# A change to a kernel

A Trainium2 kernel in raw Bass. Each change is traced through the code before it is run; then its result is given, and at the end why.

## The inputs

From the reference program:

~~~python
D_MODEL = 1024
BATCH = 1
SEQ = 512
DEPTH = 2
N_MIX_HEADS = 16
HEAD_DIM = D_MODEL // N_MIX_HEADS
N_HEADS_DIL = 6
DILATED_PAIRS = ((128, 1), (512, 4), (2048, 16))
N_HEADS_DIFF = 4
DIFF_QK_DIM = HEAD_DIM // 2
N_HEADS_SB = 6
D_MIX = (N_HEADS_DIL + N_HEADS_DIFF + N_HEADS_SB) * HEAD_DIM
IN_SIZES = (N_HEADS_DIL * HEAD_DIM,) * 3 + (N_HEADS_DIFF * 2 * DIFF_QK_DIM,) * 2 + (N_HEADS_DIFF * HEAD_DIM,) + (N_HEADS_SB * HEAD_DIM,) * 3
D_IN = sum(IN_SIZES)
D_FF = 2816
Q_BLOCK = 128
NORM_EPS = 1e-6
N_NORMS = 6
D_MIX_2 = D_MODEL
HG_WIDTH = D_MIX_2 // 2
HG_HEAD_DIM = 128
HG_HEADS = HG_WIDTH // HG_HEAD_DIM
HG_CHUNK = 64
NSA_WIDTH = D_MIX_2 - HG_WIDTH
NSA_HEAD_DIM = 64
NSA_HEADS = NSA_WIDTH // NSA_HEAD_DIM
NSA_KV_GROUPS = 2
NSA_HPG = NSA_HEADS // NSA_KV_GROUPS
CMP_BLOCK = 32
CMP_STRIDE = 16
CMP_HIDDEN = 128
SLC_BLOCK = 64
SLC_TOPK = 16
SLC_LOCAL = 2
WINDOW = 512
Q_BLOCK_2 = 64
N_BUCKETS = 32
MAX_DISTANCE = 128
ALPHA = (2.0 * DEPTH) ** 0.25
def setup_inputs(seed=0):
    out = dict(first_inputs(seed))
    for name, value in second_inputs(seed + 1).items():
        if name != "x":
            out[name + "_2"] = value
    return out
def setup_inputs(seed=0):
    import zlib
    import numpy as np
    out = dict(_drawn_inputs(seed))
    spreads = {}
    factors = {'diff_subln_gain': 3.321,
     'hg_lb_param_2': 4.544,
     'hg_norm_w_2': 8.0,
     'cmp_pos_k_2': 64.0,
     'cmp_pos_v_2': 47.011,
     'rel_bias_2': 8.0}
    for name, (base, spread) in spreads.items():
        noise = np.random.default_rng([zlib.crc32(name.encode()), seed]).standard_normal(out[name].shape)
        drawn = base * np.exp(spread * noise) if base else spread * noise
        out[name] = __import__('jax').numpy.asarray(drawn.astype(out[name].dtype))
    for name, factor in factors.items():
        out[name] = (out[name] * factor).astype(out[name].dtype)
    return out
~~~

## The kernel

This version passes the check below. Parts that the changes do not touch are left out, as marked.

~~~python
from contextlib import ExitStack
import math
import numpy as np
import concourse.bass as bass
from concourse import mybir
F32 = mybir.dt.float32
F32R = mybir.dt.float32r
BF16 = mybir.dt.bfloat16
ALU = mybir.AluOpType
ACT = mybir.ActivationFunctionType
AX_X = mybir.AxisListType.X
P = 128
S = 512
NT = S // P
D = 1024
KD = D // P
FF = 2816
KF = FF // P
DEPTH = 2
NSLOT = 2
WIDE = KD * P
# ... lines 22 to 29 left out
DH = 64
# ... lines 31 to 34 left out
NSA = 8
# ... lines 36 to 50 left out
def build(nc, t):
    ctx = ExitStack()
    with ctx:
        bank = [ctx.enter_context(nc.psum_tensor(f"bank{i}", [P, 512], F32)) for i in range(8)]
# ... lines 55 to 59 left out
        xT = at("xT", 0, [P, KD, S])
        yT = at("yT", 4096, [P, KD, S])
        hH = at("hH", 8192, [P, KD, S], F32R)
        hL = at("hL", 12288, [P, KD, S], F32R)
        ring = at("ring", 16384, [P, NSLOT, WIDE])
# ... lines 65 to 68 left out
        mats = at("mats", 26112, [P, 7, P])
        matsb = at("matsb", 27008, [P, 2, P], BF16)
        M = 27136
        guH = at("guH", M, [P, KF, S], F32R)
# ... lines 73 to 80 left out
        MW = ((nc.sbuf_usable_end - base) // 4 - M - S) // 16 * 16
# ... lines 82 to 84 left out
        acc = at("acc", M + MW, [P, S])[:, :]
        mix = at("mix", M, [P, MW])
        projT = mix[:, 0:16 * S].rearrange("p (c s) -> p c s", c=16)
        nsem = {}
        def sem(name):
            nsem[name] = ctx.enter_context(nc.semaphore(name))
            return nsem[name]
        slot_in = [sem(f"slot_in{i}") for i in range(NSLOT)]
        w_hi = sem("w_hi")
        w_lo = sem("w_lo")
        slots_done = sem("slots_done")
# ... lines 96 to 98 left out
        xsq_ready = sem("xsq_ready")
        xsq_summed = sem("xsq_summed")
        acc_steps = sem("acc_steps")
        stat_ready = sem("stat_ready")
        g_scaled = sem("g_scaled")
        h_hi = sem("h_hi")
# ... lines 105 to 107 left out
        g_free = sem("g_free")
        span_in = sem("span_in")
        silu_ready = sem("silu_ready")
        sq_ready = sem("sq_ready")
        sq_used = sem("sq_used")
# ... lines 113 to 115 left out
        x_ready = sem("x_ready")
        h_ready = sem("h_ready")
        par_in = sem("par_in")
# ... lines 119 to 121 left out
        x_in = [sem(f"x_in{i}") for i in range(4)]
        bias_out = ctx.enter_context(nc.semaphore("bias_out"))
# ... lines 124 to 149 left out
        y_done = sem("y_done")
# ... lines 151 to 154 left out
        c_ready = sem("c_ready")
# ... lines 156 to 161 stand in the diff
        c_sum = sem("c_sum")
        e_ready = sem("e_ready")
        e_sq = sem("e_sq")
        v_ready = sem("v_ready")
        var_ready = sem("var_ready")
        sub_ready = sem("sub_ready")
        w_in1 = sem("w_in1")
# ... lines 169 to 203 left out
        sq = sc.take(2 * S).rearrange("p (b s) -> p b s", b=2)
        lnv = sc.take(S)
        rs = sc.take(S)
        tmp = sc.take(2 * S).rearrange("p (b s) -> p b s", b=2)
        gnext = small[:, 344:352]
# ... lines 209 to 211 left out
        onesD, blk64, negL, ident, negones = (mats[:, i, :] for i in (MEAN, HEAD_MEAN, NEG_FROM, IDENT, NEG1))
        def slot_sem(eng, n, i=0, per=0):
            eng.wait_ge(slot_in[n % NSLOT], i * (16 * per // NSLOT) + 16 * (n // NSLOT + 1))
        def landed(eng, n, i=0, per=0):
            eng.wait_ge(w_lo, i * per + (n + 1))
        spares = set()
        ahead = set()
        by_vector = set()
        placed = {}
# ... lines 221 to 225 left out
        def parts_of(n, per=0):
            if per == 0 and n in spares:
                return spareH[:, :], spareL[:, :]
            if per == 0 and n in placed:
                return placed[n][0:2]
            if per == 0 and n in ahead:
                return aheadH[:, :], aheadL[:, :]
            return wH[:, n % NSLOT, :], wL[:, n % NSLOT, :]
        def product(eng, out, n, c0, c1, hi, lo, first, last, per=0):
# ... lines 235 to 238 left out
        def load(eng, n, src, width, i=0, per=0):
# ... lines 240 to 242 left out
        def stream(eng, layer, arr, first, count, n0, width):
            def src(k):
                return arr[bass.ds(layer, 1), bass.ds(k, 1), :, 0:width].rearrange("a b p n -> (a b p) n")
            loops = count // NSLOT
            if loops:
                with eng.Fori(0, loops) as i:
                    for k in range(NSLOT):
                        load(eng, n0 + k, src(i * NSLOT + (first + k)), width, i, NSLOT)
            for k in range(loops * NSLOT, count):
                load(eng, n0 + k, src(first + k), width)
# ... lines 253 to 258 left out
        def hi(eng, n, width=WIDE, i=0, per=0):
            if n >= total_slots[0]:
                return
            slot_sem(eng, n, i, per)
            if per:
                eng.wait_ge(slots_done, i * per + (n - NSLOT + 1))
            elif n in placed:
                eng.wait_ge(slots_done, placed[n][2])
            elif n not in spares and n not in ahead and buffer_before(n) >= 0:
                eng.wait_ge(slots_done, buffer_before(n) + 1)
            eng.activation(parts_of(n, per)[0][:, 0:width], ring[:, n % NSLOT, 0:width], ACT.Copy).then_inc(w_hi, 1)
        def lo(eng, n, width=WIDE, i=0, per=0):
            if n >= total_slots[0] or per == 0 and n in by_vector:
                return
            if per == 0 and n - 1 in by_vector:
                eng.wait_ge(w_lo, n)
            eng.wait_ge(w_hi, i * per + (n + 1))
# ... lines 276 to 282 stand in the diff
        def los(eng, a, b):
            for n in range(a, b):
                lo(eng, n, width(n))
        def add_squares(eng, r, m, i=0, per=0):
            eng.wait_ge(sq_ready, i * per + (8 * r + m + 1))
            if m == 0:
                eng.tensor_copy(acc, sq[:, 0, :]).then_inc(sq_used, 1)
                return
            if m == KD - 1:
                eng.wait_ge(stat_ready, 2 * r + 2)
                eng.sem_inc(sq_used, 1)
                return
            eng.wait_ge(sq_used, i * per + (8 * r + m + 2))
            eng.tensor_tensor(acc, acc, sq[:, m % 2, :], ALU.add).then_inc(sq_used, 1)
        def sum_x_squares(eng, p):
            eng.wait_ge(xsq_ready, 8 * p + 8)
            eng.tensor_tensor(yT[:, 0:4, :], yT[:, 0:4, :], yT[:, 4:8, :], ALU.add).then_inc(xsq_part, 1)
            eng.wait_ge(xsq_part, 2 * p + 1)
# ... lines 301 to 312 stand in the diff
                for tile in range(NT):
                    eng.matmul(bank[3][:, tile:tile + 1], acc[:, tile * P:(tile + 1) * P],
                               onesD[:, 0:1], start=True, stop=True, skip_group_check=True)
            eng.matmul(bank[6][:, :], onesD, acc, start=True, stop=True).then_inc(stat_ready, 1)
        def act_root(eng, q, eps, on=6):
            if on == 6:
                eng.wait_ge(stat_ready, q + 1)
            else:
                eng.wait_ge(sq_used, 8 * q + 8 + 2)
# ... lines 322 to 343 stand in the diff
                eng.tensor_tensor(hL[:, m, :], xT[:, m, :], hH[:, m, :], ALU.subtract).then_inc(h_ready, 1)
            else:
                eng.scalar_tensor_tensor(hL[:, m, :], xT[:, m, :], gains[:, m:m + 1], hH[:, m, :],
                                         ALU.mult, ALU.subtract).then_inc(h_ready, 1)
# ... lines 348 to 356 left out
        def vector_lo(eng, n):
            eng.wait_ge(w_hi, n + 1)
            eng.wait_ge(w_lo, n)
# ... lines 360 to 365 stand in the diff
                if m < KD:
                    moved(eng, n, m, b)
                if m + 1 < KD:
# ... lines 369 to 375 stand in the diff
                two = [(bank[b][:, :], *(v[:, kc * P:(kc + 1) * P] for v in parts_of(n + u)))
                       for u, b in enumerate(banks)]
                eng.wait_ge(h_hi, h0 + kc + 1)
                for out, a, b in two:
                    eng.matmul(out, a, hH[:, kc, :], start=(kc == 0), stop=False, skip_group_check=True)
                    eng.matmul(out, b, hH[:, kc, :], start=False, stop=False, skip_group_check=True)
                eng.wait_ge(h_ready, h0 + kc + 1)
                for out, a, b in two:
                    mm = eng.matmul(out, a, hL[:, kc, :], start=False, stop=(kc == KD - 1), skip_group_check=True)
# ... lines 385 to 390 stand in the diff
# ... lines 391 to 449 left out
        def pe_ffn(eng, c, n0, h0, free, stat=None, norm=None, halves=None):
            def slot(i, k, u, per=0, banks=None):
                n = n0 + 2 * k + u
                landed(eng, n, i, 4)
                out = bank[k + 2 * u if banks is None else banks[u]]
                for kc in range(KD):
# ... lines 456 to 466 stand in the diff
                for u in range(2):
                    slot(1, 0, u, 4, THIRD_BANKS)
                eng.wait_ge(g_scaled, KF * c + 2)
# ... lines 470 to 517 left out
        def act_y(eng, r, n1, per_tile, m, i=0, per=0):
# ... lines 519 to 521 left out
        def dve_y(eng, r, m, i=0, per=0):
            add_squares(eng, r, m, i, per)
            dst = yT[:, m, :] if per == 0 else yT[:, bass.ds(i * per + m, 1), :].rearrange("p a s -> p (a s)")
            eng.tensor_copy(dst, bank[4 + m % 2][:, :]).then_inc(y_done, 1)
        def dve_ys(eng, r, halves=False):
            dve_y(eng, r, 0)
            with eng.Fori(0, 3) as i:
# ... lines 529 to 535 stand in the diff
                eng.wait_ge(*((half_sq, 1), (sq_ready, 8 * r + 8))[t])
                eng.tensor_copy(yT[:, KD - 1, at], bank[HALF_BANKS[t]][:, at]).then_inc((half_kept, y_done)[t], 1)
# ... lines 538 to 569 left out
# ... lines 570 to 576 stand in the diff
                    eng.wait_ge(slots_done, i * 4 + (n0 + 2 * k + 1))
                    src = bank[k][:, :]
                else:
# ... lines 580 to 588 stand in the diff
                act_root(eng, stat, EPS_RMS)
# ... lines 590 to 601 left out
            with eng.Fori(1 if stat is None else 2, KF // 2) as i:
                for k in range(2):
                    silu(k, i)
                    hi(eng, n0 + 2 * k + 2, WIDE, i, 4)
# ... lines 606 to 612 stand in the diff
                    lo(eng, n0 + 2 + k, WIDE, i, 4)
# ... lines 614 to 616 left out
        def act_leave_halves(eng, n_last, n, r, q, gains):
            def squares(t):
# ... lines 619 to 626 left out
            def high(t, m):
                at = HALVES[t]
                eng.wait_ge(*((half_x, m + 1), (x_ready, m + 1))[t > 0])
                eng.activation(hH[:, m, at], xT[:, m, at], ACT.Copy,
                               scale=gains[:, m:m + 1]).then_inc((half_hi, h_hi)[t > 0], 1)
# ... lines 632 to 653 left out
        def act_down(eng, n1, take, within=None, halves=False):
# ... lines 655 to 669 left out
        def pool_down(eng, n1):
            with eng.Fori(0, KD // 2 - 1) as i:
                for s in range(6):
# ... lines 673 to 682 stand in the diff
            pool_down(eng, n0 + 2 * KF)
# ... lines 684 to 728 left out
        gcol = small[:, 0:48]
# ... lines 730 to 734 left out
        def pe_proj_T(eng, n0, a, z, banks, h0=None, stat=None):
# ... lines 736 to 779 left out
        def pe_proj_N(eng, n0, banks, w=512, per=(2, 2, 2, 2), taken=None, after={}, between={}):
# ... lines 781 to 800 left out
        def dve_proj_N(eng, n0, banks, dst, w=512, slots=4, scale=None):
# ... lines 802 to 815 left out
        stat = sc.take(64)
# ... lines 817 to 1009 left out
        def z_pair(eng, pair, parts=(0, 1, 3, 2)):
# ... lines 1011 to 1131 left out
        def pe_tile(eng, out, n0, per, m, made, parts_h, parts_l, qs=None):
# ... lines 1133 to 1144 left out
        A1, B1 = 5, 3
        A1_MADE = [(o_taken, 3), None, None, (d_out, 2), (d_out, 4)]
        B1_MADE = [(o_taken, 6), (o_taken, 7), (o_taken, 8)]
        def pe_early1(eng, m, qs=None):
# ... lines 1149 to 1156 left out
        def pe_out1(eng):
            n1 = n_out + A1
            for m, qs in ((0, (0, 1)), (1, (0, 1)), (0, (2,)), (1, (2,))) + tuple((m, None) for m in range(2, KD)):
# ... lines 1160 to 1180 stand in the diff
                landed(eng, n0 + m)
# ... lines 1182 to 1185 left out
                                 parts_h[kc], parts_l[kc], kc == 0, kc == KD - 1)
# ... lines 1187 to 1193 stand in the diff
            cuts = [0] + [names.index([n for n in names if n in found][k]) for k in (3, 6, 9)] + [len(names)]
            def clear(eng, quarter):
                mine = names[cuts[quarter]:cuts[quarter + 1]]
                first = 0
                for k in range(1, len(mine) + 1):
                    if k == len(mine) or nsem[mine[k]].num != nsem[mine[k - 1]].num + 1:
                        eng.sem_clear(range(nsem[mine[first]].num, nsem[mine[k - 1]].num + 1))
                        first = k
                for name in mine:
                    if name in found:
                        eng.sem_inc(nsem[name], found[name])
# ... lines 1205 to 1208 left out
            def _(act):
                clear(act, 1)
            @block.vector
            def _(dve):
                clear(dve, 2)
            @block.gpsimd
# ... lines 1215 to 1238 stand in the diff
            def _(sp):
                for m in range(4):
                    if m < 2:
                        load(sp, m, t["first"][m, :, :], WIDE)
# ... lines 1243 to 1256 stand in the diff
                for n, c in enumerate((0, 320)):
                    pe.matmul(bank[4 + n][0:8, 0:320], rb, onehot[:, c:c + 320], start=True, stop=True).then_inc(c_out, 1)
# ... lines 1259 to 1280 stand in the diff
                dve.tensor_copy(negR[:, 0, :], negL)
# ... lines 1282 to 1288 stand in the diff
        FFN_SLOTS = 2 * KF + 3 * KD
        A, B = 2 * KF, 3 * KD
        n_ffn0, n_in = 0, FFN_SLOTS
# ... lines 1292 to 1305 stand in the diff
            with nc.Block() as block:
                @block.sync
                def _(sp):
                    sp.dma_start(small[:, 0:48], of_layer(layer, "gains1")).then_inc(par_in, 16)
# ... lines 1310 to 1316 stand in the diff
                    sp.dma_start(tab1, t["table1"]).then_inc(tab_in, 16)
# ... lines 1318 to 1325 stand in the diff
                    pe_proj_T(pe, n_in, 0, T_FIRST, T_IN, h0=8, stat=1)
                    pe_proj_N(pe, n_in + T_FIRST, V_BANKS[0], after={2: (ln_ready, 3), 3: (r_steps, 1)})
                    pe.wait_ge(tp_free, T_FIRST)
                    pe_proj_N(pe, n_in + T_FIRST + 4, V_BANKS[1], taken=(0, 1, 2, 3))
# ... lines 1330 to 1339 stand in the diff
                    act.wait_ge(par_in, 64)
# ... lines 1341 to 1351 left out
# ... lines 1352 to 1363 stand in the diff
# ... lines 1364 to 1366 left out
                    dve.tensor_reduce(lamtmp[:, 0:2], lamprod, AX_X, ALU.add).then_inc(seq, 1)
# ... lines 1368 to 1374 stand in the diff
                    vector_lo(dve, n_in)
# ... lines 1376 to 1391 left out
# ... lines 1392 to 1398 stand in the diff
# ... lines 1399 to 1401 left out
                def _(pool):
                    pool_ffn(pool, n_ffn0)
                    los(pool, n_in + 2, n_out + 2)
# ... lines 1405 to 1411 stand in the diff
        yflat = yT[:, :, :].rearrange("p c s -> p (c s)")
# ... lines 1413 to 1561 left out
        T2_SLOT = (0, 1, 2, 7, 8, 9, 10, 11, 20, 21, 22, 23, 24, 25, 26, 27)
# ... lines 1563 to 1567 left out
        def act_turn(eng, j):
            eng.wait_ge(slots_done, n_in2 + T2_SLOT[j] + 1)
# ... lines 1570 to 1577 stand in the diff
                landed(eng, n)
            for kc in kcs:
                mm = product(eng, bank[turn_bank(j)][:, :], n, kc * P, (kc + 1) * P,
                             hH[:, kc, :], hL[:, kc, :], kc == 0, kc == KD - 1)
            if KD - 1 in kcs:
                mm.then_inc(slots_done, 1)
# ... lines 1584 to 1672 left out
            def update(u):
                h, b = divmod(u, NT)
                if b == NT - 1:
                    return
                if b == 0 and h >= 2:
                    eng.wait_ge(hrs, 2 * h - 3)
                n = 3 * h + b
                if n:
                    eng.wait_ge(st_ready, n)
                else:
                    eng.wait_ge(vp_free, 10)
                eng.matmul(bank[7][:, 0:P], KDE[:, b, h * P:(h + 1) * P], HV[:, b, h * P:(h + 1) * P],
                           start=True, stop=True).then_inc(u_ready, 1)
# ... lines 1686 to 1844 left out
        READ = ((SLC, 1), (CMP, 0), (CMP, 1), (SLC, 0), (WIN, 1), (WIN, 0))
# ... lines 1846 to 1949 left out
        def pe_early2(eng, m, qs=None):
# ... lines 1951 to 2116 left out
        def dve_sum(eng, q, n1, per_tile, m, i=0, per=0):
# ... lines 2118 to 2127 left out
        def add_output(eng, m, i=0, per=0):
# ... lines 2129 to 2185 left out
        def pool_low(eng, q, h0):
            for m in range(KD):
# ... lines 2188 to 2200 stand in the diff
            sub(0)
            eng.wait_ge(v_ready, q + 1)
            eng.tensor_tensor(rs, bank[7][:, :], lnv, ALU.subtract).then_inc(var_ready, 1)
            sub(1)
            sub(2)
# ... lines 2206 to 2212 stand in the diff
            if third is not None:
# ... lines 2214 to 2222 left out
        def act_x_scaled(eng):
            eng.activation(yT[:, KD - 1, :], xT[:, KD - 1, :], ACT.Copy, scale=ALPHA).then_inc(x_scaled, 1)
        def act_ln(eng, q, b, third, last=False):
            eng.wait_ge(y_done, 8 * q + 8 + 2)
# ... lines 2227 to 2232 stand in the diff
            eng.wait_ge(ln_ready, q + 1)
            eng.activation(norm_rs, lnv, ACT.Exp, scale=-0.5).then_inc(rs_ready, 1)
            for m in range(KD):
                eng.wait_ge(t_ready, 8 * q + m + 1)
                if not last:
                    eng.activation(hH[:, m, :], yT[:, m, :], ACT.Identity, bias=b[:, m:m + 1]).then_inc(h_hi, 1)
                eng.activation(xT[:, m, :], yT[:, m, :], ACT.Identity, bias=b[:, m:m + 1]).then_inc(x_ready, 1)
        n_in2, n_vg = 0, 16
# ... lines 2241 to 2249 stand in the diff
        ahead.update((1, n_ffn2 + 1, n_next2 + 1))
        widths += [WIDE] * n_vg + [c * VG for c in VG_ROWS]
        for layer in range(DEPTH):
            last = layer == DEPTH - 1
            if last:
                total_slots[0] = n_next2
# ... lines 2256 to 2269 stand in the diff
# ... lines 2270 to 2281 left out
                    if last:
                        for m in range(KD):
                            sp.wait_ge(x_ready, 8 + m + 1)
# ... lines 2285 to 2295 stand in the diff
# ... lines 2296 to 2312 left out
                    pe_ffn(pe, 0, n_ffn2, 8, ln_free(1), norm=1)
# ... lines 2314 to 2325 stand in the diff
# ... lines 2326 to 2353 left out
                    for m in range(KD - 1):
# ... lines 2355 to 2357 left out
# ... lines 2358 to 2367 stand in the diff
# ... lines 2368 to 2399 left out
                    dve_shifted(dve, n_ffn2 + A)
# ... lines 2401 to 2414 stand in the diff
# ... lines 2415 to 2426 left out
    mats = np.zeros((7, P, P), np.float32)
    mats[0] = -1.0
    mats[1] = 1.0 / D
    mats[2] = (j // DH == k // DH) / DH
    mats[3] = -1.0 * (j >= k)
    mats[4] = np.eye(P)
    mats[5] = j > k
    mats[6] = np.where(j >= k, -BIG, 0.0)
# ... lines 2435 to 2458 left out
def laid_out(x, norm_gains, w_ffn_gate, w_ffn_up, w_ffn_down, w_in, w_out, diff_lambda, diff_subln_gain, **second):
# ... lines 2460 to 2482 left out
# ... lines 2483 to 2491 stand in the diff
# ... lines 2492 to 2524 left out
        hq, hf, hi, hg, nq, kc, vc, ks, vs, kw, vw, gt = (w_in_2[l][:, c[i]:c[i + 1]] for i in range(12))
# ... lines 2526 to 2535 left out
        ln.append(np.concatenate([by_partition(v[l]) for v in (ln1_g_2, ln1_b_2, ln2_g_2, ln2_b_2)], 1))
# ... lines 2537 to 2550 left out
    t["spread"] = nc.dram_tensor("spread", (P, NSA, 640), F32).ap()
    t["row"] = nc.dram_tensor("row", (NSA, 640), F32).ap()
# ... lines 2553 to 2557 left out
~~~

## The check

Each version is built for the chip and then run in the instruction-level simulator with its race detector on. The run must end, and the outputs must be finite and agree with the reference within bounds. A version can fail by a data race, a semaphore race, a deadlock, NaN or inf, wrong values, a read of memory that it has not written, or a refusal by the build. The simulator fills memory that was never written with NaN and refuses most reads of bytes that still belong to an earlier tile.

## Change 1, to the kernel above

~~~diff
--- before.py
+++ after.py
@@ -156,6 +156,7 @@
         x_scaled = sem("x_scaled")
         mean_out = sem("mean_out")
         mean_kept = sem("mean_kept")
+        centred = sem("centred")
         early_mid = sem("early_mid")
         shift_ready = sem("shift_ready")
         c_sq = sem("c_sq")
@@ -276,7 +277,7 @@
             h, l = parts_of(n, per)
             eng.tensor_tensor(l[:, 0:width], ring[:, n % NSLOT, 0:width], h[:, 0:width],
                               ALU.subtract).then_inc(w_lo, 1)
-        total_slots = [3]
+        total_slots = [4]
         widths = []
         def width(n):
             return widths[n] if n < len(widths) else WIDE
@@ -301,12 +302,14 @@
             eng.tensor_tensor(yT[:, 0:2, :], yT[:, 0:2, :], yT[:, 2:4, :], ALU.add).then_inc(xsq_part, 1)
             eng.wait_ge(xsq_part, 2 * p + 2)
             eng.tensor_tensor(acc, yT[:, 0, :], yT[:, 1, :], ALU.add).then_inc(xsq_summed, 1)
-        def pe_stat_out(eng, r):
+        def pe_stat_out(eng, r, before, after, into):
             eng.wait_ge(sq_used, 8 * r + 7 + 2)
             eng.matmul(bank[6][:, :], onesD, acc, start=True, stop=False, skip_group_check=True)
+            keep_warm(eng, before, into, S // 2)
             eng.wait_ge(sq_ready, 8 * r + 8)
             eng.matmul(bank[6][:, :], onesD, sq[:, 1, :], start=False, stop=True,
                        skip_group_check=True).then_inc(stat_ready, 1)
+            keep_warm(eng, after, into)
         def pe_stat_in(eng, p, columns=False):
             eng.wait_ge(xsq_summed, p + 1)
             if columns:
@@ -322,22 +325,13 @@
             eng.activation(lnv, bank[on][:, :], ACT.Ln, bias=eps).then_inc(ln_ready, 1)
             eng.wait_ge(ln_ready, q + 1)
             eng.activation(rs, lnv, ACT.Exp, scale=-0.5).then_inc(rs_ready, 1)
-        def act_split(eng, xr, gains, squares, third=None, early_slot=None):
+        def act_split(eng, xr, gains, fourth):
             for m in range(KD):
-                if early_slot is not None and m == 2:
-                    hi(eng, early_slot)
-                if third is not None and m == KD - 1:
-                    hi(eng, third)
-                if xr is None:
-                    eng.wait_ge(x_in[m // 2], 16 if m // 2 else 32)
-                else:
-                    eng.wait_ge(x_ready, xr + m + 1)
-                if gains is None:
-                    eng.activation(hH[:, m, :], xT[:, m, :], ACT.Copy).then_inc(h_hi, 1)
-                else:
-                    eng.activation(hH[:, m, :], xT[:, m, :], ACT.Copy, scale=gains[:, m:m + 1]).then_inc(h_hi, 1)
-                if squares:
-                    eng.activation(yT[:, m, :], xT[:, m, :], ACT.Square).then_inc(xsq_ready, 1)
+                if m == 4:
+                    hi(eng, fourth)
+                eng.wait_ge(x_ready, xr + m + 1)
+                eng.activation(hH[:, m, :], xT[:, m, :], ACT.Copy, scale=gains[:, m:m + 1]).then_inc(h_hi, 1)
+                eng.activation(yT[:, m, :], xT[:, m, :], ACT.Square).then_inc(xsq_ready, 1)
         def rest(eng, h0, m, gains):
             eng.wait_ge(h_hi, h0 + m + 1)
             if gains is None:
@@ -360,6 +354,7 @@
             h, l = parts_of(n)
             eng.tensor_tensor(l, ring[:, n % NSLOT, :], h, ALU.subtract).then_inc(w_lo, 1)
         def dve_post(eng, q, n, g, third, h0=None, gains=None, b=None):
+            vector_lo(eng, third)
             eng.wait_ge(rs_ready, q + 1)
             scaled(eng, n, 0, g)
             for m in range(KD + 1):
@@ -369,7 +364,7 @@
                     scaled(eng, n, m + 1, g)
                 if m >= 1 and h0 is not None:
                     rest(eng, h0, m - 1, gains)
-            vector_lo(eng, third)
+            vector_lo(eng, third + 1)
         def pair_of(eng, n, h0, banks=(0, 2)):
             landed(eng, n + 1)
             for kc in range(KD):
@@ -385,6 +380,25 @@
                     if kc == KD - 1:
                         mm.then_inc(slots_done, 1)
         THIRD_BANKS = (4, 5)
+        JOINT_BANKS = (0, 2, 1)
+        def joint_of(eng, n, h0, banks):
+            landed(eng, n + len(banks) - 1)
+            for kc in range(KD):
+                eng.wait_ge(h_hi, h0 + kc + 1)
+                for u, b in enumerate(banks):
+                    high, low = (v[:, kc * P:(kc + 1) * P] for v in parts_of(n + u))
+                    eng.matmul(bank[b][:, :], high, hH[:, kc, :], start=(kc == 0), stop=False, skip_group_check=True)
+                    eng.matmul(bank[b][:, :], low, hH[:, kc, :], start=False, stop=False, skip_group_check=True)
+                eng.wait_ge(h_ready, h0 + kc + 1)
+                for u, b in enumerate(banks):
+                    mm = eng.matmul(bank[b][:, :], parts_of(n + u)[0][:, kc * P:(kc + 1) * P], hL[:, kc, :],
+                                    start=False, stop=(kc == KD - 1), skip_group_check=True)
+                    if kc == KD - 1:
+                        mm.then_inc(slots_done, 1)
+        def keep_warm(eng, times, into, columns=S):
+            for _ in range(times):
+                eng.matmul(bank[into][:, 0:columns], ident, mats[:, 0:columns // P, :], start=True, stop=True,
+                           skip_group_check=True)
         HALVES = (slice(0, S // 2), slice(S // 2, S), slice(0, S))
         SPLIT = 3
         HALF_BANKS = (5, 3)
@@ -456,11 +470,12 @@
                     mm = product(eng, out[:, :], n, kc * P, (kc + 1) * P,
                                  hH[:, kc, :], hL[:, kc, :], kc == 0, kc == KD - 1, per)
                 mm.then_inc(slots_done, 1)
-            if n0:
-                eng.wait_ge(g_free, KF * c + 1)
+            eng.wait_ge(g_free, KF * c + 2)
+            if norm is not None:
                 pair_of(eng, n0, h0)
-            eng.wait_ge(g_free, KF * c + 2)
-            slot(0, 1, 0)
+                slot(0, 1, 0)
+            elif n0:
+                joint_of(eng, n0, h0, JOINT_BANKS)
             slot(0, 1, 1)
             if stat is not None:
                 pe_stat_in(eng, stat)
@@ -529,7 +544,10 @@
                 for m in (1, 2):
                     dve_y(eng, r, m, i, 2)
             if not halves:
-                dve_y(eng, r, KD - 1)
+                eng.wait_ge(sq_ready, 8 * r + 8)
+                eng.tensor_copy(yT[:, KD - 1, :], bank[5][:, :]).then_inc(y_done, 1)
+                eng.wait_ge(stat_ready, 2 * r + 2)
+                eng.sem_inc(sq_used, 1)
         def dve_leave_halves(eng, n, r, q, g, h0, gains):
             def kept(t):
                 at = HALVES[t]
@@ -570,7 +588,7 @@
             eng.sem_inc(sq_used, 1)
             chunks(1, 0, SPLIT)
             chunks(2, SPLIT, KD)
-        def act_silu(eng, c, n0, stat=None, third=False):
+        def act_silu(eng, c, n0, stat=None):
             def silu(k, i=0):
                 if stat is None:
                     eng.wait_ge(g_free, i * 2 + (KF * c + k + 1))
@@ -580,9 +598,8 @@
                     eng.wait_ge(g_scaled, i * 2 + (KF * c + k + 1))
                     src = tmp[:, k, :]
                 eng.activation(tmp[:, k, :], src, ACT.Silu).then_inc(silu_ready, 1)
-            if n0 and not third:
-                hi(eng, n0 + 2)
-            hi(eng, n0 + 3)
+            if stat is None:
+                hi(eng, n0 + 3)
             hi(eng, n0 + 4)
             if stat is not None:
                 hi(eng, n0 + 5)
@@ -606,7 +623,7 @@
                     hi(eng, n0 + 2 * k + 3, WIDE, i, 4)
             eng.preload_act_table_set(EXP_LN)
         def pool_silu(eng, n0):
-            for k in range(0 if n0 else 1, 4):
+            for k in range(0 if n0 else 2, 4):
                 lo(eng, n0 + 2 + k)
             with eng.Fori(1, KF // 2) as i:
                 for k in range(4):
@@ -673,10 +690,11 @@
                     lo(eng, n1 + s + 2, WIDE, i, 6)
             for s in range(6):
                 lo(eng, n1 + 3 * (KD - 2) + s + 2, WIDE)
-        def act_ffn(eng, c, r, n0, q, third=False, halves=False):
-            act_silu(eng, c, n0, q, third)
+        def act_ffn(eng, c, r, n0, q, halves=False):
+            act_silu(eng, c, n0, q)
             act_down(eng, n0 + 2 * KF, lambda m, i, per: act_y(eng, r, n0 + 2 * KF, 3, m, i, per), halves=halves)
             if not halves:
+                hi(eng, n0 + FFN_SLOTS + 2)
                 act_root(eng, q + 1, EPS_RMS)
         def pool_ffn(eng, n0):
             pool_silu(eng, n0)
@@ -1160,21 +1178,31 @@
                 if qs is None:
                     eng.wait_ge(y_done, 8 + m + 1)
                 pe_tile(eng, bank[4 + m % 2][:, :], n1, B1, m, B1_MADE, OUT_H[A1:], OUT_L[A1:], qs)
+        OUT_SQ = (3, 7)
         def act_out1(eng):
             for m in range(KD):
                 eng.wait_ge(y_done, 8 + m + 3)
                 eng.wait_ge(sq_used, 8 + m + 1)
-                eng.activation(sq[:, m % 2, :], yT[:, m, :], ACT.Square).then_inc(sq_ready, 1)
-                if m in (1, 4, 6):
-                    hi(eng, n_out + A1 + 2 + (1, 4, 6).index(m))
+                to = bank[OUT_SQ[m % 2]][:, :] if m < KD - 1 else sq[:, 1, :]
+                eng.activation(to, yT[:, m, :], ACT.Square).then_inc(sq_ready, 1)
+                if m in (1, 3, 5, 7):
+                    hi(eng, n_out + A1 + 2 + (1, 3, 5, 7).index(m))
         def dve_out1(eng):
+            def add(m):
+                eng.wait_ge(sq_ready, 8 + m + 1)
+                if m == 0:
+                    eng.tensor_copy(acc, bank[OUT_SQ[0]][:, :]).then_inc(sq_used, 1)
+                    return
+                eng.wait_ge(sq_used, 8 + m + 2)
+                eng.tensor_tensor(acc, bank[OUT_SQ[m % 2]][:, :], acc, ALU.add).then_inc(sq_used, 1)
             eng.wait_ge(early_out, KD)
             for m in range(KD):
+                if m:
+                    add(m - 1)
                 eng.wait_ge(*tile_end(n_out + A1, B1, m, KD - 1))
                 eng.tensor_tensor(yT[:, m, :], bank[4 + m % 2][:, :], early[:, m, :], ALU.add).then_inc(y_done, 1)
-                if m:
-                    add_squares(eng, 1, m - 1)
-            add_squares(eng, 1, KD - 1)
+            eng.wait_ge(stat_ready, 4)
+            eng.sem_inc(sq_used, 1)
         def pe_out(eng, n0, free, made, parts_h, parts_l):
             def col(m):
                 free(eng, m)
@@ -1187,7 +1215,7 @@
                 mm.then_inc(slots_done, 1)
             for m in range(KD):
                 col(m)
-        found = {"slot_in0": 32, "slot_in1": 32, "w_hi": 3, "w_lo": 3, "slots_done": 2, "h_hi": KD, "h_ready": KD,
+        found = {"slot_in0": 48, "slot_in1": 32, "w_hi": 4, "w_lo": 4, "slots_done": 3, "h_hi": KD, "h_ready": KD,
                  "xsq_ready": KD, "g_free": 2, "sq_used": 2, "y_done": 2}
         def start_layer(block):
             names = sorted(nsem, key=lambda name: nsem[name].num)
@@ -1215,24 +1243,39 @@
             def _(pool):
                 clear(pool, 3)
         onehot, rb, rows8 = mix[0:33, 0:640], mix[0:33, 640:648], mix[0:8, 648:1288]
-        spread = mix[:, 14336:14336 + NSA * 640].rearrange("p (h x) -> p h x", h=NSA)
         def bias_table(first, count, step):
             return bass.AP(tensor=t["spread"].tensor, offset=first * 640 + P - 1,
                            ap=[[NSA * 640 - 1, P], [step * 640, count], [1, S]])
         spares.add(2)
         ahead.add(1)
-        by_vector.add(0)
+        by_vector.update((0, 1))
         def pe_first(eng):
-            for n, b in enumerate((0, 2)):
+            def high(n, kc, v, first=False):
+                return eng.matmul(bank[JOINT_BANKS[n]][:, :], parts_of(n)[0][:, kc * P:(kc + 1) * P], v[:, kc, :],
+                                  start=first, stop=False, skip_group_check=True)
+            def low(n, kc):
+                return eng.matmul(bank[JOINT_BANKS[n]][:, :], parts_of(n)[1][:, kc * P:(kc + 1) * P], hH[:, kc, :],
+                                  start=False, stop=(kc == KD - 1), skip_group_check=True)
+            eng.wait_ge(w_hi, 1)
+            for kc in range(KD + 1):
+                if kc < KD:
+                    eng.wait_ge(h_hi, kc + 1)
+                    high(0, kc, hH, kc == 0)
+                if kc:
+                    if kc == 1:
+                        landed(eng, 0)
+                    eng.wait_ge(h_ready, kc)
+                    high(0, kc - 1, hL)
+                    mm = low(0, kc - 1)
+            mm.then_inc(slots_done, 1)
+            for n in (1, 2):
+                eng.wait_ge(w_hi, n + 1)
+                for kc in range(KD):
+                    high(n, kc, hH, kc == 0)
+                    high(n, kc, hL)
                 landed(eng, n)
                 for kc in range(KD):
-                    a, c = (v[:, kc * P:(kc + 1) * P] for v in parts_of(n))
-                    eng.wait_ge(h_hi, kc + 1)
-                    eng.matmul(bank[b][:, :], a, hH[:, kc, :], start=(kc == 0), stop=False, skip_group_check=True)
-                    eng.matmul(bank[b][:, :], c, hH[:, kc, :], start=False, stop=False, skip_group_check=True)
-                    eng.wait_ge(h_ready, kc + 1)
-                    mm = eng.matmul(bank[b][:, :], a, hL[:, kc, :], start=False, stop=(kc == KD - 1),
-                                    skip_group_check=True)
+                    mm = low(n, kc)
                 mm.then_inc(slots_done, 1)
         with nc.Block() as block:
             @block.sync
@@ -1243,14 +1286,12 @@
                     sp.dma_start(xT[:, 2 * m:2 * m + 2, :], t["xT"][:, 2 * m:2 * m + 2, :]).then_inc(x_in[m], 16)
                 sp.wait_ge(c_done, 2)
                 sp.dma_start(t["row"], rows8).then_inc(w_in1, 16)
-                for n in range(2, 4):
+                sp.dma_start(mats[:, :, :], t["mats"]).then_inc(par_in, 16)
+                for n in range(2, 5):
                     load(sp, n, t["first"][n, :, :], WIDE)
-                sp.dma_start(mats[:, :, :], t["mats"]).then_inc(par_in, 16)
                 sp.wait_ge(w_in1, 16)
-                sp.dma_start(spread, t["row"].unsqueeze(0).broadcast_to([P, NSA, 640])).then_inc(w_in1, 16)
-                sp.wait_ge(w_in1, 32)
-                sp.dma_start(t["spread"], spread).then_inc(bias_out, 16)
-                slot_sem(sp, 3)
+                sp.dma_start(t["spread"], t["row"].unsqueeze(0).broadcast_to([P, NSA, 640])).then_inc(bias_out, 16)
+                slot_sem(sp, 4)
             @block.tensor
             def _(pe):
                 pe.wait_ge(tab_in, 48)
@@ -1259,22 +1300,31 @@
                 pe_first(pe)
             @block.scalar
             def _(act):
-                act.dma_start(gnext, t["gfirst"]).then_inc(x_in[0], 16)
                 act.dma_start(onehot, t["onehot"]).then_inc(tab_in, 16)
                 act.dma_start(rb[0:32, :], t["rel_bias"]).then_inc(tab_in, 16)
                 act.dma_start(rb[32:33, :], t["one8"]).then_inc(tab_in, 16)
+                act.dma_start(gnext, t["gfirst"]).then_inc(x_in[0], 16)
                 act.preload_act_table_set(EXP_LN)
                 hi(act, 0)
-                act_split(act, None, gnext, True, early_slot=1)
+                for m in range(KD):
+                    if m == 2:
+                        hi(act, 1)
+                    act.wait_ge(x_in[m // 2], 16 if m // 2 else 32)
+                    act.activation(hH[:, m, :], xT[:, m, :], ACT.Copy, scale=gnext[:, m:m + 1]).then_inc(h_hi, 1)
                 hi(act, 2)
+                for m in range(KD):
+                    act.activation(yT[:, m, :], xT[:, m, :], ACT.Square).then_inc(xsq_ready, 1)
+                hi(act, 3)
             @block.vector
             def _(dve):
                 for n, c in enumerate((0, 320)):
                     dve.wait_ge(c_out, n + 1)
                     dve.tensor_copy(rows8[:, c:c + 320], bank[4 + n][0:8, 0:320]).then_inc(c_done, 1)
-                vector_lo(dve, 0)
+                dve.wait_ge(w_hi, 1)
+                dve.tensor_tensor(parts_of(0)[1], ring[:, 0, :], parts_of(0)[0], ALU.subtract).then_inc(w_lo, 1)
                 for m in range(KD):
                     rest(dve, 0, m, gnext)
+                vector_lo(dve, 1)
                 dve.wait_ge(par_in, 16)
                 dve.tensor_copy(matsb[:, 0, :], ident)
                 dve.tensor_copy(matsb[:, 1, :], mats[:, MASK, :])
@@ -1282,7 +1332,7 @@
                 dve.tensor_copy(negR[:, 1, :], negones)
             @block.gpsimd
             def _(pool):
-                los(pool, 1, 3)
+                los(pool, 2, 4)
         by_vector.clear()
         with nc.Block() as block:
             start_layer(block)
@@ -1292,14 +1342,17 @@
         n_out = n_in + N_IN
         n_ffn1 = n_out + KD
         n_next = n_ffn1 + FFN_SLOTS
-        total_slots[0] = n_next + 3
-        spares.update((2, n_ffn1 + 2, n_next + 2))
-        by_vector.update((3, n_in - 1, n_in, n_in + 1, n_in + 2, n_in + 3, n_ffn1 + 2, n_ffn1 + 3, n_next + 2))
+        total_slots[0] = n_next + 4
+        spares.update((2, n_ffn1 + 2))
+        by_vector.update((n_in - 1, n_in, n_in + 1, n_in + 2, n_in + 3, n_ffn1 + 2, n_ffn1 + 3, n_next + 2, n_next + 3))
         ahead.update((1, n_in, n_ffn1 + 1, n_next + 1))
         def place(v, k):
             return v[:, k:k + 2, :].rearrange("p c s -> p (c s)")
         placed.update({n_in + 1: (place(guL, 4), place(guL, 6), n_in - 2),
-                       n_in + 2: (place(guH, 5), place(guH, 7), n_in - 1)})
+                       n_in + 2: (place(guH, 5), place(guH, 7), n_in - 1),
+                       n_ffn1: (place(guH, 16), place(guH, 18), n_out + A1),
+                       n_next: (place(guH, 0), place(guH, 2), n_next - 2),
+                       n_next + 2: (place(guH, 4), place(guH, 6), n_next - 2)})
         def of_layer(layer, name):
             return t[name][bass.ds(layer, 1), :, :].rearrange("a p n -> (a p) n")
         for layer in range(DEPTH):
@@ -1310,7 +1363,7 @@
                     sp.dma_start(small[:, 98:100], of_layer(layer, "subg")).then_inc(par_in, 16)
                     sp.dma_start(lam_in[:, 0:129], of_layer(layer, "lam")).then_inc(par_in, 16)
                     sp.dma_start(gnext, of_layer(layer, "gnext")).then_inc(par_in, 16)
-                    stream(sp, layer, t["w8_1"], 4, A - 4, n_ffn0 + 4, WIDE)
+                    stream(sp, layer, t["w8_1"], 5, A - 5, n_ffn0 + 5, WIDE)
                     stream_down(sp, layer, t["down_1"], 0, n_ffn0 + A)
                     stream(sp, layer, t["w8_1"], A, 4, n_in, WIDE)
                     sp.wait_ge(slots_done, n_in)
@@ -1318,8 +1371,8 @@
                     stream(sp, layer, t["w8_1"], A + 4, N_IN + KD - 4, n_in + 4, WIDE)
                     stream(sp, layer, t["w8_1"], A + N_IN + KD, A, n_ffn1, WIDE)
                     stream_down(sp, layer, t["down_1"], B, n_ffn1 + A)
-                    stream(sp, layer, t["next_1"], 0, 4, n_next, WIDE)
-                    slot_sem(sp, n_next + 3)
+                    stream(sp, layer, t["next_1"], 0, 5, n_next, WIDE)
+                    slot_sem(sp, n_next + 4)
                 @block.tensor
                 def _(pe):
                     pe_ffn(pe, 0, n_ffn0, 0, rms_free(0), stat=0, halves=0)
@@ -1330,10 +1383,10 @@
                     pe_soft(pe)
                     pe_stick(pe)
                     pe_out1(pe)
-                    pe_stat_out(pe, 1)
+                    pe_stat_out(pe, 1, 1, 4, 7)
                     pe_ffn(pe, 1, n_ffn1, 16, rms_free(2), stat=2)
-                    pe_stat_out(pe, 2)
-                    pair_of(pe, n_next, 24)
+                    pe_stat_out(pe, 2, 0, 4, 3)
+                    joint_of(pe, n_next, 24, JOINT_BANKS if layer < DEPTH - 1 else (0, 2, 7))
                 @block.scalar
                 def _(act):
                     act_ffn(act, 0, 0, n_ffn0, 0, halves=True)
@@ -1352,12 +1405,11 @@
                     act_stick(act)
                     act_out1(act)
                     act_root(act, 3, EPS_RMS)
-                    act_split(act, 8, gcol[:, 32:40], True, n_ffn1 + 2)
-                    act_ffn(act, 1, 2, n_ffn1, 4, third=True)
-                    act_split(act, 16, gnext, True, n_next + 2)
+                    act_split(act, 8, gcol[:, 32:40], n_ffn1 + 3)
+                    act_ffn(act, 1, 2, n_ffn1, 4)
+                    act_split(act, 16, gnext, n_next + 3)
                 @block.vector
                 def _(dve):
-                    vector_lo(dve, 3)
                     sum_x_squares(dve, 0)
                     dve.wait_ge(par_in, 64)
                     dve.tensor_scalar(ghalf, gcol, 0.5, None, ALU.mult).then_inc(seq, 1)
@@ -1368,7 +1420,6 @@
                     dve.tensor_scalar(subg, subg, small[:, 99:100], None, ALU.mult).then_inc(seq, 1)
                     dve.wait_ge(seq, 4)
                     dve.wait_ge(rs_ready, 1)
-                    dve.wait_ge(bias_out, 16)
                     dve_ffn(dve, 0, n_ffn0, True)
                     dve_ys(dve, 0, halves=True)
                     vector_lo(dve, n_in - 1)
@@ -1392,7 +1443,6 @@
                     dve_stick(dve)
                     dve_out1(dve)
                     dve_post(dve, 3, 8, gcol[:, 24:32], n_ffn1 + 2, 16, gcol[:, 32:40])
-                    vector_lo(dve, n_ffn1 + 3)
                     sum_x_squares(dve, 2)
                     dve.wait_ge(rs_ready, 5)
                     dve_ffn(dve, 1, n_ffn1, True)
@@ -1405,7 +1455,6 @@
                     pool_diff(pool)
                     los(pool, n_out + 2, n_ffn1 + 2)
                     pool_ffn(pool, n_ffn1)
-                    lo(pool, n_next + 2)
             with nc.Block() as block:
                 start_layer(block)
         HQ, HGT, NQ, KCM, VCM, KSL, KWI = 0, 4, 8, 12, 13, 14, 15
@@ -1570,8 +1619,8 @@
             p = T2_ORDER[j]
             eng.activation(projT[:, p, :], bank[turn_bank(j)][:, :], ACT.Copy,
                            scale=-DH ** -0.5 if NQ <= p < NQ + 4 else 1.0).then_inc(tp_free, 1)
-        def pe_turn(eng, j, kcs=range(KD)):
-            n = n_in2 + T2_SLOT[j]
+        def pe_turn(eng, j, kcs=range(KD), slot=None):
+            n = n_in2 + T2_SLOT[j] if slot is None else slot
             if 0 in kcs:
                 if j > 2:
                     eng.wait_ge(tp_free, j if j >= T2_EARLY else j - 1)
@@ -2188,13 +2237,22 @@
                 eng.wait_ge(h_hi, h0 + m + 1)
                 eng.wait_ge(x_ready, 8 * q + m + 1)
                 eng.tensor_tensor(hL[:, m, :], xT[:, m, :], hH[:, m, :], ALU.subtract).then_inc(h_ready, 1)
+        mean = sq[:, 1, :]
+        SUB_BY_POOL = range(4, KD)
+        def pool_centre(eng):
+            eng.wait_ge(mean_kept, 2)
+            for m in SUB_BY_POOL:
+                eng.tensor_tensor(yT[:, m, :], yT[:, m, :], mean, ALU.subtract).then_inc(centred, 1)
         def dve_ln(eng, q, g, third):
             def sub(m):
                 if m == KD - 1:
                     eng.wait_ge(y_done, 8 * q + 8 + 2)
                 eng.tensor_tensor(yT[:, m, :], yT[:, m, :], bank[6][:, :], ALU.subtract).then_inc(sub_ready, 1)
             def scale(m):
-                eng.wait_ge(sub_ready, 8 * q + m + 1)
+                if third is None and m in SUB_BY_POOL:
+                    eng.wait_ge(centred, m - SUB_BY_POOL[0] + 1)
+                else:
+                    eng.wait_ge(sub_ready, 8 * q + m + 1)
                 eng.scalar_tensor_tensor(yT[:, m, :], yT[:, m, :], g[:, m:m + 1], norm_rs,
                                          ALU.mult, ALU.mult).then_inc(t_ready, 1)
             eng.wait_ge(e_sq, q + 1)
@@ -2206,7 +2264,7 @@
             eng.wait_ge(rs_ready, q + 1)
             scale(0)
             for m in range(KD):
-                if m + 3 < KD:
+                if m + 3 < (KD if third is not None else SUB_BY_POOL[0]):
                     sub(m + 3)
                 if m + 1 < KD:
                     scale(m + 1)
@@ -2227,6 +2285,8 @@
             eng.activation(sq[:, 0, :], yT[:, KD - 1, :], ACT.Square).then_inc(c_sq, 1)
             eng.wait_ge(e_ready, q + 1)
             eng.activation(lnv, bank[6][:, :], ACT.Square).then_inc(e_sq, 1)
+            if last:
+                eng.activation(mean, bank[6][:, :], ACT.Copy).then_inc(mean_kept, 1)
             hi(eng, third)
             eng.wait_ge(var_ready, q + 1)
             eng.activation(lnv, rs, ACT.Ln, bias=EPS_LN).then_inc(ln_ready, 1)
@@ -2241,9 +2301,10 @@
         n_out2 = 28
         n_ffn2 = n_out2 + KD
         n_next2 = n_ffn2 + FFN_SLOTS
-        total_slots[0] = n_next2 + 3
+        total_slots[0] = n_next2 + 4
         spares.clear()
         spares.update((2, n_ffn2 + 2, n_next2 + 2))
+        placed.clear()
         by_vector.clear()
         by_vector.update((n_ffn2 + 2, n_next2 + 2))
         ahead.clear()
@@ -2256,14 +2317,13 @@
             with nc.Block() as block:
                 @block.sync
                 def _(sp):
-                    stream(sp, layer, t["w8_2"], 4, 1, n_in2 + 4, WIDE)
+                    stream(sp, layer, t["w8_2"], 5, 1, n_in2 + 5, WIDE)
                     sp.dma_start(par, of_layer(layer, "par2")).then_inc(par_in, 16)
                     sp.dma_start(small[:, 0:32], of_layer(layer, "ln2")).then_inc(par_in, 16)
                     sp.dma_start(flags, of_layer(layer, "flags")).then_inc(par_in, 16)
                     sp.dma_start(T2[:, 2:4, :], of_layer(layer, "lbp")).then_inc(par_in, 16)
                     sp.dma_start(valid, t["valid"]).then_inc(par_in, 16)
                     sp.dma_start(w1k, of_layer(layer, "w1k")).then_inc(w_in1, 16)
-                    stream(sp, layer, t["w8_2"], 5, 1, n_in2 + 5, WIDE)
                     sp.dma_start(w1v, of_layer(layer, "w1v")).then_inc(w_in1, 16)
                     stream(sp, layer, t["w8_2"], 6, 2, n_in2 + 6, WIDE)
                     sp.dma_start(mix[:, span_at:span_at + 2048], t["table2"]).then_inc(span_in, 16)
@@ -2285,11 +2345,10 @@
                             sp.dma_start(t["out"][:, m:m + 1, :], xT[:, m:m + 1, :]).then_inc(io, 16)
                         sp.wait_ge(io, 16 * KD)
                     else:
-                        stream(sp, layer, t["next_2"], 0, 4, n_next2, WIDE)
-                        slot_sem(sp, n_next2 + 3)
+                        stream(sp, layer, t["next_2"], 0, 5, n_next2, WIDE)
+                        slot_sem(sp, n_next2 + 4)
                 @block.tensor
                 def _(pe):
-                    pe_turn(pe, 2)
                     pe_proj_N(pe, n_in2 + 3, (1, 3, 4, 5))
                     pe_compress(pe)
                     pe_turn(pe, 3)
@@ -2314,12 +2373,12 @@
                     pe_layer_norm(pe, 1)
                     if not last:
                         pair_of(pe, n_next2, 16)
+                        pe_turn(pe, 2, slot=n_next2 + 2)
                 @block.scalar
                 def _(act):
+                    hi(act, n_in2 + 4)
                     for j in range(3):
                         act_turn(act, j)
-                        if j:
-                            hi(act, n_in2 + j + 2)
                     act.preload_act_table_set(EXP_LN)
                     hi(act, n_in2 + 5)
                     for n in range(3):
@@ -2358,10 +2417,11 @@
                         if m == KD - 3:
                             hi(act, n_ffn2 + 1)
                     act_ln(act, 0, b1, n_ffn2 + 2)
-                    act_silu(act, 0, n_ffn2, third=True)
+                    act_silu(act, 0, n_ffn2)
                     act_x_scaled(act)
                     act_down(act, n_ffn2 + A, lambda m, i, per: None, act_squares)
                     act_ln(act, 1, b2, n_next2 + 2, last)
+                    hi(act, n_next2 + 3)
                 @block.vector
                 def _(dve):
                     dve.wait_ge(par_in, 80)
@@ -2401,14 +2461,16 @@
                     dve_ln(dve, 1, g2, None if last else n_next2 + 2)
                 @block.gpsimd
                 def _(pool):
-                    los(pool, 3, n_in2 + 22)
+                    los(pool, 4, n_in2 + 22)
                     pool_hgrn(pool)
                     los(pool, n_out2 + 2, n_ffn2 + 2)
                     pool_low(pool, 0, 8)
                     pool_ffn(pool, n_ffn2)
-                    if not last:
+                    if last:
+                        pool_centre(pool)
+                    else:
                         pool_low(pool, 1, 16)
-                        lo(pool, n_next2 + 2)
+                        lo(pool, n_next2 + 3)
             if not last:
                 with nc.Block() as block:
                     start_layer(block)
@@ -2483,9 +2545,9 @@
     keep = np.broadcast_to(np.array([1.0 - i for i in init], np.float32).reshape(DEPTH, 1, 1), (DEPTH, P, 1))
     a["subg"] = np.concatenate([gain, keep], 2)
     laid_out_2(a, **second)
-    a["first"] = a["w8_1"][0, 0:4]
-    a["next_1"] = np.stack([a["w8_1"][l, 0:4] for l in range(1, DEPTH)] + [a["w8_2"][0, 0:4]])
-    a["next_2"] = np.stack([a["w8_2"][l, 0:4] for l in range(1, DEPTH)] + [a["w8_2"][0, 0:4]])
+    a["first"] = a["w8_1"][0, 0:5]
+    a["next_1"] = np.stack([a["w8_1"][l, 0:5] for l in range(1, DEPTH)] + [a["w8_2"][0, 0:5]])
+    a["next_2"] = np.stack([a["w8_2"][l, 0:5] for l in range(1, DEPTH)] + [a["w8_2"][0, 0:5]])
     return {k: np.ascontiguousarray(v) for k, v in a.items()}
 def bucket(n):
     exact = 16
~~~

### Trace

1. Hunks in order.
- New semaphore `centred`; `total_slots` 3→4.
- `pe_stat_out` gains `keep_warm` matmuls into bank 7 or 3.
- `act_split`: `hi(fourth)` at m=4. `dve_post`: `vector_lo(third)` first, `third+1` last.
- New `joint_of` (banks 0, 2, 1) and `keep_warm`; `pe_ffn` start rewritten.
- `dve_ys` last chunk inlined. `act_silu`, `pool_silu`, `act_ffn`: hi/lo indices shift.
- `act_out1`/`dve_out1`: squares pass through banks 3 and 7.
- `found`: slot_in0 48, w_hi 4, w_lo 4, slots_done 3.
- First block: `spread` staging removed for a DRAM→DRAM broadcast; `pe_first` does three slots; queues reordered.
- Model 1: `placed`, `spares`, `by_vector`, five prefetched slots; `vector_lo(dve, 3)`, `dve.wait_ge(bias_out, 16)` and `lo(pool, n_next + 2)` removed.
- Model 2: `pe_turn(slot=)`, `mean`, `pool_centre`, `placed.clear()`, shifted streams.
- Host arrays `0:5`.

2. First block counts. Loads 0 to 4 give slot_in0 = 48 (0, 2, 4) and slot_in1 = 32. `hi` 0..3 gives w_hi = 4. Lows: 0 and 1 on the vector engine, 2 and 3 on pool; `lo(2)` has `n - 1 in by_vector`, so it waits `w_lo >= 2`, then w_lo reaches 4. `pe_first` makes three `slots_done` increments. `hi(3)` writes `wH[1]`; slot 1 is in `ahead`, slot 2 in `spares`, so nothing earlier uses it. All values agree with `found`.

3. `pe_first` data waits. Slot 0, kc=0: `w_hi 1`, `h_hi 1`, start=True on bank 0. At kc=1: `landed(0)`, `h_ready 1`, then hL chunk 0 and low chunk 0. At kc=8: `h_ready 8`, stop on low chunk 7. Slots 1 and 2 wait `w_hi n+1` and `landed(n)` and start banks 2 and 1 with start=True. Is there a cycle? The vector low of slot 0 itself waits for w_hi 1 only, behind the two `rows8` copies, which wait for `c_out` from PE matmuls issued before `pe_first`; `vector_lo(1)` follows the eight `rest` calls, which need h_hi only; `hi(1)` at m=2 itself waits for load 1 only. No cycle. The squares read xT after the same engine's `x_in` waits.

4. Removed `spread` staging. Old waits: `w_in1 32`, and the store incrementing `bias_out`. The new DMA still waits `w_in1 16` before reading `t["row"]`. Only the source repeats; the Trainium skill, "DMA: Bandwidth & Descriptors", allows a repeated source and forbids a destination element named twice, and the destination is plain. `bias_out` is created outside `nsem`, so `clear` leaves it at 16 across blocks.

5. Removed `dve.wait_ge(bias_out, 16)`. In the old code the store read `spread` in `mix[:, 14336:...]`; `mix` and `guH` both start at M, so the wait kept `dve_ffn` from overwriting the store's SBUF source. That source is gone. Did the wait also order the readers of `t["spread"]` (`bias_table`)? The same skill page states that a DMA reading what another DMA wrote must wait on its semaphore, and `slot_sem(sp, 4)` covers ring load 4 only. The callers of `bias_table` are left out, so whether they wait on `bias_out` cannot be seen.

6. Model 1 slot numbers: A=44, FFN_SLOTS=68, n_in=68. Layer start, n0=0, stat=0, norm None: neither branch of `pe_ffn` runs, `slot(0, 1, 1)` is n=3 on bank 3, `landed` w_lo 4, met by `found`. `act_silu` skips `hi(3)` and does `hi(4)`, `hi(5)`. `pool_silu` runs k=2,3: `lo(4)`, `lo(5)`. The stream starts at slot 5: `5 % 2 = 1`, 39 loads, 19 loops of 2 plus slot 43. `slot_sem(5)` expects slot_in1 ≥ 48, one load above 32. The sequence holds.

7. Second FFN. `hi(n_ffn1+k)` comes at m=1,3,5,7 from `n_out+7`: that is n_out+7, n_ffn1, n_ffn1+1, n_ffn1+2 (n_ffn1 = n_out+8). `act_split` adds n_ffn1+3 at m=4. Lows: pool up to n_ffn1+1, `dve_post` n_ffn1+2 then +3. Does `vector_lo(third)` before `rs_ready` deadlock? `hi(n_ffn1+2)` follows the last square and precedes `act_root`; it needs load n_ffn1+2, which needs ring slot freed by pool's `lo(n_ffn1)`. `dve_out1` ends on `stat_ready 4`, which needs `sq_ready 16`, given before that `hi`. No cycle. `joint_of` needs `landed(n+2)` only. `hi(n+3)` at m=4 writes `wH[(n+3)%2]`; n+1 is ahead, so the earlier user is n−1, an output slot already done.

8. Banks 3 and 7 in out1. Square m waits `sq_used 8+m+1`. With base 2+8, `add(j)` raises sq_used to 11+j; square m=2 waits 11, so `add(0)` has read bank 3. Square 6 waits 15, after `add(4)`. Adds run j=0..6; the final `sem_inc` is the eighth, total 18. `add(m)` has one PSUM input, which is legal; ScalarE writes fp32. `keep_warm` into bank 7 follows `sq_used >= 17`, after `add(6)` and hence `add(5)`, the last bank 7 reader. The first squares wait `y_done 11`, which follows `early_out 8`; the earlier users of banks 3 and 7 in `pe_stick` are left out.

9. `keep_warm` operand: `mats[:, 0:4, :]` is 512 fp32 columns, one bank; `mats[:, 0:2, :]` feeds 256. It sits between start and stop on bank 6, but the Trainium skill, "PSUM — Partial Sum Buffer", limits a first matmul's clearing to its own bank. Bank 3 at r=2 follows `sq_ready 24`, after the down projection consumed every gu chunk.

10. End of model 1. `hi(n_next+2)` in `act_ffn`, into `guH[4:8]`, waits `slots_done n_next-2`. Down slots are n_next−24..n_next−1, three per tile; count n_next−2 leaves slots n_next−2 and n_next−1 running. By the sibling entries (n_in+1 in chunks 4..7 at n_in−2), only the first third of chunks, 0..7, is released then; chunks 0..7 are what both new entries use. `n_ffn1` in `guH[16:20]` is mix words 8192..10239; what lives there during out1 is left out. With n_next = n_ffn1+68, `hi(n_next+3)` and the vector lows complete w_hi and w_lo. The last layer's banks (0, 2, 7) must match `turn_bank(2)`, left out; the removed `pe_turn(pe, 2)` for j=2 has no `tp_free` wait to lose.

11. Model 2. Non-last: `dve_ln` lows n_next2+2, pool lows +3 after `w_lo` wait, `hi(+3)` is last on ACT. Loads: five, `slot_sem(+4)`. Start: `hi(4)`, `hi(5)`, `los` from 4. n_next2=104 is even, so parity fits `found`.

12. Last norm. `mean = sq[:, 1, :]` is copied from bank 6 by ScalarE right after `e_sq` is raised. The vector engine waits `e_sq q+1`, then `sub(0)` reads bank 6. Old code: ScalarE's only bank 6 read, the Square, ended before `e_sq`. Now `activation(mean, bank[6], Copy)` is the next ScalarE instruction, and the printed `dve_ln` lines show `wait_ge(e_sq, q + 1)` then `sub(0)`, with no `mean_kept` wait; `sub(1)` and `sub(2)` follow likewise. Two engines read bank 6, all partitions, unordered. The PSUM page counts read against read on one bank and quadrant as a collision. At most one unprinted line lies near that wait, and the hunk header leaves no room for an added one. `pool_centre` waits `mean_kept 2`, and `scale(m)` waits `centred` 1..4 for m=4..7; chunk 7's Square precedes the copy on ScalarE.

13. Weighing. Counts and deadlock checks close. Step 12 is the one printed unordered pair: a read-read bank conflict in the last layer, present on every schedule. Step 5 rests on unseen lines and would be the same class, earlier. The forecast is a data race, with a fair chance of a pass if the detector does not count two readers.

Verdict before the run: it fails with a data race (chance of passing: 40 in 100).

### Result

The version failed with a data race.

~~~text
PsumBankConflict: PSUM bank conflict (core 0): DVE READ(bank6) and the earlier Activation READ(bank6) both use PSUM bank 6, partitions 0-31, and nothing orders them: the earlier instruction is Activation instruction #1797 and engine DVE is only synchronized with Activation instructions through #1796.
Prior Instruction I-21102 : ACT Activation out=[dt.float32@work_56_set+512:[[3072, 128], [1, 512]]] in=[dt.float32@bank6_set:[[512, 128], [1, 512]], 0, 1, 0] func=ActivationFunctionType.Copy  update:S[mean_kept]++1
Current Instruction I-22377 : DVE TensorTensor wait:S[e_sq]>=2 out=[dt.float32@yT_50_set:[[4096, 128], [1, 512]]] in=[dt.float32@yT_50_set:[[4096, 128], [1, 512]], dt.float32@bank6_set:[[512, 128], [1, 512]]] op=AluOpType.subtract  update:S[sub_ready]++1
  F
~~~

## Trying a fix

Step 12 found this fault: Activation #1797 is the added `mean` copy, while `e_sq` >= 2 synchronizes DVE only through #1796, the Square. The copy can be made to finish under that count. Placing it before the Square does this without another wait; no other printed place shows the slip.

~~~diff
--- before.py
+++ after.py
@@ -2285,7 +2285,7 @@
             eng.activation(sq[:, 0, :], yT[:, KD - 1, :], ACT.Square).then_inc(c_sq, 1)
             eng.wait_ge(e_ready, q + 1)
-            eng.activation(lnv, bank[6][:, :], ACT.Square).then_inc(e_sq, 1)
             if last:
                 eng.activation(mean, bank[6][:, :], ACT.Copy).then_inc(mean_kept, 1)
+            eng.activation(lnv, bank[6][:, :], ACT.Square).then_inc(e_sq, 1)
             hi(eng, third)
             eng.wait_ge(var_ready, q + 1)
~~~

Both ScalarE reads still follow `e_ready`, and `e_sq` now rises after both, so every `sub` is ordered behind them. No count changes, and the Square touches neither `yT` nor `mean`. The remaining risk is `pool_centre`, which the stopped run may not have reached: its `mean_kept` 2 needs exactly one earlier increment, likely in a left-out line, and its `yT` writes rely on earlier readers being done. A pass is likelier than not. Chance of passing: 85 in 100.

The patched version passed the check.

The run confirms that the conflict is gone and that `mean_kept` reaches 2 without a reported deadlock or race; the patched version was not run on a chip. The patch cures the fault: `e_sq` now rises after both ScalarE reads of bank 6. It gives up the last layer's overlap of the copy with `sub(0)`. Where the forecast puts the earlier `mean_kept` increment rested on left-out lines, as it said.

## Why change 1 failed

The rule is in the Trainium skill, "PSUM — Partial Sum Buffer": two engines on one bank and quadrant collide, read against read included. Before the change the Square was the only printed ScalarE read of bank 6 in `act_ln`, and `e_sq` covered it.

By that page a chip would be harmed when the reads overlap: error status 1004 and wrong data for the readers (not run on a chip).

The trace in hindsight. Step 12 decided it. Step 5's reason is too weak, though: `guH` has `KF * S` = 11264 words per partition from M and ends before word 14336, where `spread` began, so the overlap that the old wait guarded likely lies with a buffer whose placement is left out, such as `guL`. The result settles step 13's doubt: the detector counts two readers of one bank. Step 5's doubt over the removed `bias_out` wait is settled for the simulator only: the patched version changes neither that wait nor its DMA, and no second fault was reported. Steps 5, 8 (earlier users of banks 3 and 7) and 10 (`placed` chunks, `turn_bank(2)`) rested on left-out lines. Step 7's release of the ring slot relied on the unprinted `load`. Its claim that `joint_of` needs `landed(n+2)` only is too narrow: `joint_of` also waits on `h_hi` and `h_ready` for each `kc`. Step 10 names too wide a target for `hi(n_next+2)`: the high part goes into `guH[4:6]`, and `guH[6:8]` takes the low part.

To carry over. When a change adds a PSUM read on one engine after the instruction whose semaphore hands that bank to another engine, check that the new read is ordered before or after each access by the other engine to the same bank and quadrant. Two reads by different engines need this ordering too.
